# A change to a kernel

A Trainium2 kernel in raw Bass. Each change is traced through the code before it is run; then its result is given, and at the end why.

## The inputs

From the reference program:

~~~python
D_MODEL = 1024
BATCH = 1
SEQ = 512
DEPTH = 1
SB_HEADS = 8
SB_HEAD_DIM = 64
SB_WIDTH = SB_HEADS * SB_HEAD_DIM
SB_BLOCK = 128
GLA_HEADS = 4
GLA_DK = 64
GLA_DV = 128
GLA_KW = GLA_HEADS * GLA_DK
GLA_VW = GLA_HEADS * GLA_DV
GLA_RANK = 16
GLA_TAU = 16.0
GLA_CHUNK = 64
D_FF = 2816
CONV_WIDTH = 3
EPS = 1e-6
IN_SIZES = (SB_WIDTH, SB_WIDTH, SB_WIDTH,
            GLA_KW, GLA_KW, GLA_VW, GLA_VW,
            GLA_RANK,
            D_MODEL, D_MODEL)
IN_TOTAL = sum(IN_SIZES)
DEPTH_2 = 2
GRID_W = 64
POOL_WINDOWS = (2, 4, 8, 16)
N_POOL_GROUPS = 4
POOL_GROUP_DIM = D_MODEL // 8
POOL_DIM = N_POOL_GROUPS * POOL_GROUP_DIM
ATT_HEADS = 8
ATT_KV_HEADS = 2
ATT_HEAD_DIM = D_MODEL // 16
ATT_Q_DIM = ATT_HEADS * ATT_HEAD_DIM
ATT_KV_DIM = ATT_KV_HEADS * ATT_HEAD_DIM
Q_BLOCK = 128
ROPE_THETA = 10000.0
EVEN_IN_DIM = POOL_DIM + ATT_Q_DIM + 2 * ATT_KV_DIM
EVEN_MIX_DIM = POOL_DIM + ATT_Q_DIM
MLSTM_HEADS = 8
MLSTM_QK_DIM = D_MODEL // 16
N_GATES = 4 * MLSTM_HEADS
def setup_inputs(seed=0):
    out = dict(first_inputs(seed))
    for name, value in second_inputs(seed + 1).items():
        if name != "x":
            out[name + "_2"] = value
    return out
def setup_inputs(seed=0):
    import zlib
    import numpy as np
    out = dict(_drawn_inputs(seed))
    spreads = {}
    factors = {'norm_mix_g': 2.862,
     'b_gate': 8.0,
     'b_alpha': 3.321,
     'gla_norm_g': 7.572,
     'norm_ffn_g': 3.556,
     'conv_b': 8.0,
     'ev_b_pool_2': 5.955,
     'ev_q_gain_2': 8.0,
     'ev_k_gain_2': 8.0,
     'od_conv_b_2': 24.249}
    for name, (base, spread) in spreads.items():
        noise = np.random.default_rng([zlib.crc32(name.encode()), seed]).standard_normal(out[name].shape)
        drawn = base * np.exp(spread * noise) if base else spread * noise
        out[name] = __import__('jax').numpy.asarray(drawn.astype(out[name].dtype))
    for name, factor in factors.items():
        out[name] = (out[name] * factor).astype(out[name].dtype)
    return out
~~~

## The kernel

This version passes the check below. Parts that the changes do not touch are left out, as marked.

~~~python
from contextlib import ExitStack
import math
import numpy as np
import concourse.bass as bass
from concourse import mybir
F = mybir.dt.float32
R = mybir.dt.float32r
ALU = mybir.AluOpType
ACT = mybir.ActivationFunctionType
AX_X = mybir.AxisListType.X
P = 128
T = 512
TB = T // P
D = 1024
KT = D // P
FF = 2816
HALF = FF // P // 2
# ... lines 18 to 20 left out
SB_H, SB_D = 8, 64
# ... lines 22 to 53 left out
C0, KIND, COUNT = {}, {}, {}
_c = 0
for _name, _k, _cnt in STAGES:
    C0[_name], KIND[_name], COUNT[_name] = _c, _k, _cnt
# ... lines 58 to 67 left out
def build(nc, xT, w2048, w1024, w1408, ada, c_d, par_d, cst_d, gla_d, rope_d, pool_d, outT):
    with ExitStack() as ctx:
        def sb(name, shape, dt=F):
            return ctx.enter_context(nc.sbuf_tensor(name, shape, dt))
        def sem(name):
            return ctx.enter_context(nc.semaphore(name))
        h = sb("h", [P, KT, T])
        xh, xl = sb("xh", [P, KT, T], R), sb("xl", [P, KT, T], R)
        raw = sb("raw", [P, 2, 2048])
        wh, wl = sb("wh", [P, 2, 2048], R), sb("wl", [P, 2, 2048], R)
        zh, zl = sb("zh", [P, HALF, T], R), sb("zl", [P, HALF, T], R)
# ... lines 79 to 85 left out
        arena = sb("arena", [P, 32, T])
        pairs = ctx.enter_context(nc.psum_tensor("pairs", [P, 4, T], F))
        aux = ctx.enter_context(nc.psum_tensor("aux", [P, 4, T], F))
        def pc(name, i=0, n=1):
            return par[:, PAR_COLS[name][0] + i:PAR_COLS[name][0] + i + n]
# ... lines 91 to 94 left out
        raw_full = [sem("raw_full0"), sem("raw_full1")]
        hi_done, lo_done = sem("hi_done"), sem("lo_done")
        mm_done = sem("mm_done")
        drained = sem("drained")
        consts, par_in = sem("consts"), sem("par_in")
        x_in = [sem(f"x_in{i}") for i in range(4)]
        ones_in = sem("ones_in")
        half_in = [sem("half_in0"), sem("half_in1")]
        half_hi, half_lo = sem("half_hi"), sem("half_lo")
        HW = 1024
        stored = sem("stored")
        def chunk_loop(eng, stage, body, lo=0, hi=None):
            c0 = C0[stage]
            c, end = c0 + lo, c0 + (COUNT[stage] if hi is None else hi)
            while c < end and c < 2:
                body(c, c % 2, c - c0)
                c += 1
            pairs_n = (end - c) // 2
            if pairs_n > 1:
                with eng.Fori(0, pairs_n) as i:
                    body(i * 2 + c, c % 2, i * 2 + (c - c0))
                    body(i * 2 + (c + 1), (c + 1) % 2, i * 2 + (c + 1 - c0))
            elif pairs_n == 1:
                body(c, c % 2, c - c0)
                body(c + 1, (c + 1) % 2, c + 1 - c0)
            c += 2 * pairs_n
            if c < end:
                body(c, c % 2, c - c0)
# ... lines 123 to 125 left out
        def s(name):
            if name not in S:
                S[name] = sem(name)
            return S[name]
# ... lines 130 to 132 left out
        NORM_TO = {"n_mix": "sb_q", "n_ffn": "up0", "n_final": "pool_u", "n_e2": "e_up0", "n_o1": "ml_qk",
                   "n_o2": "o_up0"}
        NORM_OF_STAGE = {stage: name for name, stage in NORM_AFTER.items() if stage}
# ... lines 136 to 138 left out
        sq_zero, zeroed = s("sq_zero"), s("zeroed")
        sq_done, sq_acc = s("sq_done"), s("sq_acc")
        sq_sum = s("sq_sum")
        rstd_done = s("rstd_done")
        u_hi, u_ready, u_free = s("u_hi"), s("u_ready"), s("u_free")
# ... lines 144 to 148 left out
        SQ_ACC = arena[:, 26, :]
        GQ_SQ = [arena[:, 8, :], arena[:, 9, :]]
        GQ_ACC = arena[:, 15, :]
        RSTD = arena[:, 30, :]
# ... lines 153 to 171 left out
        def tile_act(a, name, k, slot):
            n = NORM_OF[name]
            if not (is_static(k) and k < 2):
                a.wait_ge(sq_acc, k + (KT * n - 1))
            elif n:
                a.wait_ge(sq_sum, n)
            tile = h[:, bass.ds(k, 1), :].rearrange("p a t -> p (a t)")
            a.activation(SQ[slot], tile, ACT.Square).then_inc(sq_done, 1)
            if name == "n_final":
                if not (is_static(k) and k < 2):
                    a.wait_ge(gq_acc, k - 1)
                else:
                    a.wait_ge(gsc_done, 1)
                a.activation(GQ_SQ[slot], tile, ACT.Square, scale=pc_at("norm_final", k)).then_inc(gq_done, 1)
            elif name == "n_o1" and is_static(k) and k < 2:
                a.wait_ge(mod_done, 4)
            a.activation(u_of(name)[0][:, bass.ds(k, 1), :].rearrange("p a t -> p (a t)"), tile, ACT.Copy,
                         scale=gain_at(name, k)).then_inc(u_hi, 1)
        def square_zero(v, name):
            n = NORM_OF[name]
            if n:
                v.wait_ge(sq_sum, n)
            v.memset(SQ_ACC, 0.0).then_inc(sq_zero, 1)
            v.wait_ge(sq_zero, n + 1)
        def tile_dve(v, name, k, slot):
            n = NORM_OF[name]
            v.wait_ge(sq_done, k + (KT * n + 1))
            if not (is_static(k) and k < 1):
                v.wait_ge(sq_acc, k + KT * n)
            v.tensor_tensor(SQ_ACC, SQ_ACC, SQ[slot], ALU.add).then_inc(sq_acc, 1)
            if name == "n_final":
                v.wait_ge(gq_done, k + 1)
                if not (is_static(k) and k < 1):
                    v.wait_ge(gq_acc, k)
                v.tensor_tensor(GQ_ACC, GQ_ACC, GQ_SQ[slot], ALU.add).then_inc(gq_acc, 1)
            v.wait_ge(u_hi, k + (KT * n + 1))
# ... lines 208 to 251 stand in the diff
            if name == "n_final":
                a.activation(RBOTH, LNV, ACT.Exp, scale=-1.0).then_inc(f_r1, 1)
                a.activation(RSTD, LNV, ACT.Exp, scale=-0.5).then_inc(f_r1, 1)
                a.wait_ge(f_step, 2)
                a.activation(LN2, LN2, ACT.Ln, scale=1.0 / D, bias=pc("eps")).then_inc(f_step, 1)
                a.wait_ge(f_step, 4)
                a.activation(RSTD_PS, LN2, ACT.Exp, scale=-0.5).then_inc(s("norm_ln"), 1)
                a.activation(RBOTH, LN2, ACT.Exp, scale=-0.5).then_inc(rstd_done, 1)
            else:
                a.activation(RSTD_PS, LNV, ACT.Exp, scale=-0.5).then_inc(s("norm_ln"), 1)
                a.activation(RSTD, LNV, ACT.Exp, scale=-0.5).then_inc(rstd_done, 1)
            c0 = C0[NORM_TO[name]]
            if NORM_TO[name] in ADA_OF:
                ada_first(a, NORM_TO[name])
            for k in range(KT):
                a.wait_ge(xn_done, KT * n + k + 1)
                if name in SHIFTED:
                    if k < KT - 1:
                        a.wait_ge(u_free, (KT - 1) * SHIFTED[name] + k + 1)
                    else:
                        a.wait_ge(mm_done, c0 + 1)
                    a.activation(xh[:, k, :], XN[:, k % 2, :], ACT.Identity, bias=shift_at(name, k)).then_inc(xh_done, 1)
                else:
                    a.activation(xh[:, k, :], XN[:, k % 2, :], ACT.Copy).then_inc(xh_done, 1)
                if k == 2 and name in SHIFTED:
# ... lines 277 to 283 stand in the diff
            n = NORM_OF[name]
            p.wait_ge(ones_in, 16)
            if n:
                p.wait_ge(rstd_done, n)
            p.wait_ge(sq_acc, KT * (n + 1))
            p.matmul(aux[:, 0, :], cm("ones"), SQ_ACC, start=True, stop=True).then_inc(sq_sum, 1)
            if name == "n_final":
                p.wait_ge(gq_acc, KT)
                p.matmul(aux[:, 2, :], cm("ones"), GQ_ACC, start=True, stop=True).then_inc(f_step, 1)
        def shift_pe(p, name, slot):
            p.wait_ge(sh_lo, SHIFTED[name] + 1)
            for k in range(KT):
                for w in (wh, wl):
                    mm = p.matmul(aux[0:2, 1, 0:256], shs[:, k, :], w[:, slot, k * 256:(k + 1) * 256],
                                  start=(k == 0 and w is wh), stop=(k == KT - 1 and w is wl),
                                  skip_group_check=True)
            mm.then_inc(sh_mm, 1)
        def shift_sum_pe(p, name):
            p.wait_ge(sh_row, SHIFTED[name] + 1)
            for m in range(2):
# ... lines 304 to 321 stand in the diff
                    p.matmul(pairs[:, 2 * slot + m, :], wh[:, slot, at:at + P], uh[:, k, :], start=(k == 0), stop=False)
                    p.matmul(pairs[:, 2 * slot + m, :], wl[:, slot, at:at + P], uh[:, k, :], start=False, stop=False)
                    mm = p.matmul(pairs[:, 2 * slot + m, :], wh[:, slot, at:at + P], ul[:, k, :], start=False,
                                  stop=(k == KT - 1))
                if k < KT - 1:
                    if name in SHIFTED:
# ... lines 328 to 334 stand in the diff
            if name in SHIFTED:
                shift_sum_pe(p, name)
        def renorm_dve(v, name):
            n, c = NORM_OF[name], C0[NORM_TO[name]]
            slot = c % 2
            both = pairs[:, 2 * slot:2 * slot + 2, :]
# ... lines 341 to 350 stand in the diff
                v.tensor_tensor(both, both, rstd, ALU.mult).then_inc(rn_step, 1)
                v.wait_ge(sh_mm, 2 * q + 2)
                v.tensor_copy(wsh[:, :], aux[:, 1, 256:258]).then_inc(sh_sum, 1)
                v.wait_ge(rn_step, q + 1)
                v.wait_ge(sh_sum, q + 1)
                if name == "n_final":
                    for m in range(2):
                        ins = v.tensor_scalar(UP[:, m, PAD:PAD + T], pairs[:, 2 * slot + m, :], wsh[:, m:m + 1], None,
                                              ALU.add)
                        if m == 0:
                            ins.then_inc(renormed, 1)
                    ins.then_inc(drained, 1)
                    return
                for m in range(2):
# ... lines 365 to 370 stand in the diff
                v.wait_ge(sh_hi, SHIFTED[name] + 1)
                v.tensor_tensor(shs[:, :, 1], shift_at(name, 0, KT), shs[:, :, 0].bitcast(F), ALU.subtract
                                ).then_inc(sh_lo, 1)
            if name == "n_final":
                v.wait_ge(f_r1, 1)
                v.wait_ge(f_step, 1)
                v.tensor_tensor(LN2, aux[:, 2, :], RBOTH, ALU.mult).then_inc(f_step, 1)
# ... lines 378 to 383 stand in the diff
                        v.wait_ge(x_ready, KT * n + k - 1)
                    v.scalar_tensor_tensor(XN[:, k % 2, :], h[:, k, :], gain_at(name, k), RSTD_PS, ALU.mult, ALU.mult
                                           ).then_inc(xn_done, 1)
                if k:
                    v.wait_ge(xh_done, KT * n + k)
                    src, dst = XN[:, (k - 1) % 2, :], xl[:, k - 1, :]
                    hi = xh[:, k - 1, :].bitcast(F)
                    if name in SHIFTED:
                        v.scalar_tensor_tensor(dst, src, shift_at(name, k - 1), hi, ALU.add, ALU.subtract
# ... lines 393 to 400 stand in the diff
            if not (is_static(c) and c < 2):
                a.wait_ge(mm_done, c - 1)
            a.activation(wh[:, slot, :], raw[:, slot, :], ACT.Copy).then_inc(hi_done, 1)
        def linear_pe(p, stage, ready=None, norm=None, lo=0, hi=None, mid=None):
# ... lines 405 to 418 stand in the diff
                            at = k * 256 + m * P
                            mm = p.matmul(pairs[:, 2 * slot + m, :], w[:, slot, at:at + P], (xh, xl)[part][:, k, :],
                                          start=(k == 0 and w is wh and part == 0), stop=(k == KT - 1 and part == 1))
                mm.then_inc(mm_done, 1)
# ... lines 423 to 429 stand in the diff
                    p.wait_ge(hid_done, l + (UP_N[stage] * HALF - 1))
                else:
                    p.wait_ge(drained, c - 1)
                src = (zh, zl) if stage in ("att_out", "ml_out") else (xh, xl)
                if kind in ("F", "KV"):
                    for m in range(2 if kind == "F" else 1):
# ... lines 436 to 445 left out
                if kind in ("T", "KV"):
                    n = 256 if kind == "T" else P
                    for tb in range(TB):
# ... lines 449 to 454 left out
                        for k in range(KT):
                            if in_halves and tb == 0 and k == KT // 2:
                                p.wait_ge(lo_done, c + 1)
# ... lines 458 to 462 left out
                if kind in ("S", "B", "D"):
                    src = (xh, xl) if kind == "S" else (zh, zl)
                    tiles = {"S": [range(KT)], "B": [range(4), range(4, 8)], "D": [range(HALF)]}[kind]
                    for m, ks in enumerate(tiles):
                        for k in ks:
                            for w, part in passes:
                                mm = p.matmul(pairs[:, 2 * slot + m, :], w[:, slot, k * P:(k + 1) * P],
                                              src[part][:, k, :],
                                              start=(k == ks[0] and w is wh and part == 0),
                                              stop=(k == ks[-1] and part == 1))
# ... lines 473 to 479 stand in the diff
                halves = stage in HALF_OF
                src = (zh, zl) if kind in ("B", "D") or stage in ("att_out", "ml_out") else (xh, xl)
                tiles = {"F": [range(KT)] * 2, "B": [range(4), range(4, 8)], "D": [range(HALF)]}[kind]
                for m, ks in enumerate(tiles):
                    for k in ks:
                        if m == 0 or kind == "B":
                            p.wait_ge(*ready(k))
                        if stage == "out" and m == 0 and k == KT // 2:
                            p.wait_ge(lo_done, c + 1)
                        at = k * 256 + m * P if kind == "F" else k * P
                        for w, part in passes:
                            mm = p.matmul(pairs[:, 2 * slot + m, :], w[:, slot, at:at + P], src[part][:, k, :],
                                          start=(k == ks[0] and w is wh and part == 0),
                                          stop=(k == ks[-1] and part == 1))
# ... lines 494 to 500 stand in the diff
            elif stage in UP_N:
                chunk_loop(p, stage, body, hi=2)
                chunk_loop(p, stage, body, lo=2)
            elif ready:
                chunk_loop(p, stage, first_z, hi=1)
                chunk_loop(p, stage, body, lo=1)
            else:
                chunk_loop(p, stage, body, lo=lo, hi=hi)
        def hi_only(a, stage):
            last = 1 if end_of(stage) == N_CHUNKS else 0
            norm = NORM_OF_STAGE.get(stage)
            lo = 1 if KIND[stage] == "D" else 0
            def body(c, slot, l):
                if not (KIND[stage] == "D" and is_static(l) and l == 0):
                    hi_part(a, c + 1, 1 - slot)
                if norm and KIND[stage] == "D":
                    if is_static(l) and l == 0:
                        return
                    a.wait_ge(drained, c)
                    tile_act(a, norm, l - 1, 1 - slot)
                elif norm:
                    a.wait_ge(res_half, l + (HALF_OF[stage] + 1))
                    tile_act(a, norm, l * 2, 0)
                    a.wait_ge(drained, c + 1)
                    tile_act(a, norm, l * 2 + 1, 1)
            if norm:
                chunk_loop(a, stage, body, hi=3)
                chunk_loop(a, stage, body, lo=3, hi=COUNT[stage] - last)
                if KIND[stage] == "D":
                    a.wait_ge(drained, end_of(stage))
                    tile_act(a, norm, KT - 1, (end_of(stage) - 1) % 2)
            else:
                chunk_loop(a, stage, body, lo=lo, hi=COUNT[stage] - last)
        def drain_copy(v, stage, dst, scale=1.0, lo=0):
            def body(c, slot, l):
                v.wait_ge(mm_done, c + 1)
                src = pairs[:, 2 * slot:2 * slot + 2, :]
                if KIND[stage] == "T":
                    src = src.rearrange("p b (t n) -> p (b t) n", n=256)
                v.tensor_scalar(dst(l), src, scale, None, ALU.mult).then_inc(drained, 1)
            chunk_loop(v, stage, body, lo=lo)
        def drain_residual(v, stage, gate=None):
            norm = NORM_OF_STAGE.get(stage)
            def add(l, ps):
# ... lines 545 to 548 left out
            def body(c, slot, l, before=True):
                if KIND[stage] == "D":
                    v.wait_ge(mm_done, c + 1)
                    add(l, pairs[:, 2 * slot:2 * slot + 1, :]).then_inc(drained, 1)
# ... lines 553 to 556 left out
                else:
                    v.wait_ge(mm_half, l + (HALF_OF[stage] + 1))
                    add(l * 2, pairs[:, 2 * slot:2 * slot + 1, :]).then_inc(res_half, 1)
                    if before:
                        tile_dve(v, norm, l * 2 - 1, 1)
                    v.wait_ge(mm_done, c + 1)
                    add(l * 2 + 1, pairs[:, 2 * slot + 1:2 * slot + 2, :]).then_inc(drained, 1)
# ... lines 564 to 587 left out
        def up_open_act(a, stage):
            slot = C0[stage] % 2
            a.wait_ge(renormed, NORM_OF[NORM_INTO[stage]])
            if stage == "up0":
                a.activation(apad[slot][:, 2:T + 2], pairs[:, 2 * slot, :], ACT.Copy).then_inc(a_copied, 1)
            else:
                a.activation(ACTV[:, slot, :], pairs[:, 2 * slot, :], ACT.Silu).then_inc(act_done, 1)
# ... lines 595 to 597 left out
        def up_act(a, stage):
# ... lines 599 to 602 left out
            def body(c, slot, l, ahead=True, open_=True):
                f = l + n0
                if open_:
                    a.wait_ge(mm_done, c + 1)
                if first:
                    if open_:
                        a.activation(apad[slot][:, 2:T + 2], pairs[:, 2 * slot, :], ACT.Copy).then_inc(a_copied, 1)
# ... lines 610 to 613 left out
                else:
                    if open_:
                        a.activation(ACTV[:, slot, :], pairs[:, 2 * slot, :], ACT.Silu).then_inc(act_done, 1)
# ... lines 617 to 620 left out
                a.activation(zh[:, bass.ds(l, 1), :], HID[:, slot:slot + 1, :], ACT.Copy).then_inc(hid_hi, 1)
# ... lines 622 to 632 left out
        def up_dve(v, stage):
# ... lines 634 to 636 left out
            def body(c, slot, l):
                f = l + n0
                if first:
                    v.wait_ge(a_copied, f + 1)
                    w = lambda tap: pc_at("conv_w", l + (tap * 22 + half))
                    v.tensor_scalar(CONV[:, slot, :], apad[slot][:, 0:T], w(0), pc_at("conv_b", l + half),
                                    ALU.mult, ALU.add).then_inc(conv_step, 1)
                    v.wait_ge(conv_step, f * 2 + 1)
                    v.scalar_tensor_tensor(CONV[:, slot, :], apad[slot][:, 1:T + 1], w(1), CONV[:, slot, :],
                                           ALU.mult, ALU.add).then_inc(conv_step, 1)
                    v.wait_ge(conv_step, f * 2 + 2)
                    v.scalar_tensor_tensor(CONV[:, slot, :], apad[slot][:, 2:T + 2], w(2), CONV[:, slot, :],
                                           ALU.mult, ALU.add).then_inc(conv_done, 1)
# ... lines 650 to 653 left out
                v.tensor_tensor(zl[:, bass.ds(l, 1), :], HID[:, slot:slot + 1, :],
                                zh[:, bass.ds(l, 1), :].bitcast(F), ALU.subtract).then_inc(drained, 1)
# ... lines 656 to 671 left out
        def ada_load(sp, stage, slot, l):
            for i in range(ADA_OF[stage][1]):
                A, at = ada_at(stage, slot, l, i)
                if not (is_static(A) and A < ADA_SLOTS):
                    sp.wait_ge(ada_done, A - (ADA_SLOTS - 1))
                sp.dma_start(ada_raw[:, at, :], ada[bass.ds(A, 1), :, :].rearrange("a p n -> p (a n)")
                             ).then_inc(ada_full[at], 16)
        def ada_dve(v, stage, slot, l):
            for i in range(ADA_OF[stage][1]):
                A, at = ada_at(stage, slot, l, i)
                v.wait_ge(ada_full[at], A * 4 + (16 - 4 * at))
                v.scalar_tensor_tensor(ada_raw[:, at, :], ada_raw[:, at, :], 1.0, cond_row[:, :], ALU.mult, ALU.mult,
                                       accum_out=mod_raw[:, bass.ds(A, 1)]).then_inc(ada_done, 1)
# ... lines 685 to 692 left out
        SBQ, SBK = arena[:, 0:4, :], arena[:, 4:8, :]
# ... lines 694 to 1058 left out
        def gla_act(a):
# ... lines 1060 to 1078 left out
            def hi(l):
# ... lines 1080 to 1112 left out
        def gla_dve(v):
# ... lines 1114 to 1135 left out
            def scaled(j):
                for hd in (2 * j, 2 * j + 1):
                    v.wait_ge(g_rs, hd + 1)
                    if j:
                        v.wait_ge(z_lo, 4 + hd - 1)
                    t = G_T[:, hd % 2, :]
                    v.scalar_tensor_tensor(t, aux[:, hd % 2, :], pc("gla_g", hd), G_RS[:, hd % 2, :], ALU.mult, ALU.mult
                                           ).then_inc(g_t1, 1)
                    v.wait_ge(g_t1, hd + 1)
                    v.tensor_tensor(t, t, GR[hd], ALU.mult).then_inc(g_t2, 1)
                for hd in (2 * j, 2 * j + 1):
                    v.wait_ge(z_hi, 4 + hd + 1)
                    v.tensor_tensor(zl[:, 4 + hd, :], G_T[:, hd % 2, :], zh[:, 4 + hd, :].bitcast(F), ALU.subtract
                                    ).then_inc(z_lo, 1)
# ... lines 1150 to 1238 left out
        def pool_u_dve(v, l):
# ... lines 1240 to 1247 left out
            for g in (2 * l, 2 * l + 1):
                done = sum(i + 2 for i in range(g))
# ... lines 1250 to 1385 left out
        def kv_pe(p, m, k0=0, k1=KT):
            slot = C_KV % 2
            if m == 0 and k0 == 0:
                p.wait_ge(lo_done, C_KV + 1)
# ... lines 1390 to 1395 left out
            if k1 == KT:
                mm.then_inc(mm_done if m else kv_half, 1)
# ... lines 1398 to 1478 left out
        def front_act(a):
# ... lines 1480 to 1492 left out
            a.wait_ge(mm_done, C_KV + 1)
            a.activation(A_VT, V_BANK, ACT.Copy).then_inc(drained, C_KV + 1 - C_Q)
            a.wait_ge(v_turned, 1)
            a.activation(AV, V_TURN.rearrange("p (b n) -> p b n", n=P), ACT.Copy).then_inc(v_copied, 1)
        def att_act(a):
# ... lines 1498 to 1505 left out
            def copy_t(n):
# ... lines 1507 to 1511 left out
                a.activation(APT[n // 2 % 2][:, :, (n % 2) * P:(n % 2 + 1) * P],
                             aux[:, 0:2, :].rearrange("p j (s t) -> p (j s) t", t=P), ACT.Copy).then_inc(e_tc, 1)
            def out_hi(pr):
                a.wait_ge(valued, 2 * (pr + 1))
                a.activation(zh[:, 4 + pr, :], aux[:, 2 + pr % 2, :], ACT.Copy).then_inc(z_hi, 1)
# ... lines 1517 to 1545 left out
        def att_dve(v):
# ... lines 1547 to 1557 left out
            for n in range(AN):
# ... lines 1559 to 1566 left out
                ins.then_inc(e_pn, 1)
                if n == 0:
                    pool_lo_dve(v, 2)
                    pool_lo_dve(v, 3)
                    rope_k_dve(v, 1)
                if 4 <= n < 4 + KT:
                    v.scalar_tensor_tensor(h[:, n - 4, :], h[:, n - 4, :], pc("norm_final", n - 4), RSTD, ALU.mult,
                                           ALU.mult).then_inc(s("h_final"), 1)
                if n % TB == 2 and n > 2:
                    out_lo(n // TB - 1)
            out_lo(ATT_H // 2 - 1)
        flat = arena[:, :, :].rearrange("p a b -> p (a b)")
        MVX = flat[:, 0:TB * ML_H * 129].rearrange("p (b h n) -> p b h n", b=TB, n=129)
        MQK = arena[:, 9:17, :]
        CPAD = [arena[:, 17 + 2 * i:19 + 2 * i, :].rearrange("p a b -> p (a b)")[:, 0:T + 4] for i in range(4)]
        CO = aux[:, 0:4, :]
        m_conv, m_silu = sem("m_conv"), sem("m_silu")
        def conv5_dve(v):
# ... lines 1585 to 1589 left out
            def body(c, slot, l):
                if is_static(l) and l == 0:
                    v.wait_ge(renormed, NORM_OF["n_o1"])
                v.wait_ge(mm_done, c + 1)
# ... lines 1594 to 1598 left out
                for m in range(2):
# ... lines 1600 to 1605 left out
                    for tap in range(1, 5):
# ... lines 1607 to 1612 left out
                        v.scalar_tensor_tensor(out, src0, w(tap), src1, ALU.mult, ALU.add).then_inc(m_conv, 1)
# ... lines 1614 to 1631 left out
        def v_drain(v, l):
# ... lines 1633 to 1636 left out
            v.wait_ge(mm_done, c + 1)
# ... lines 1638 to 1641 left out
        def rows_dve(v):
            b = pairs[:, 2 * (C_G % 2), :]
            r40 = lambda n: rows[n][0:GROW, :]
            v.wait_ge(mm_done, C_G + 1)
            v.tensor_scalar(r40("gi"), b[0:GROW, :], pc("gate_b", 0)[0:GROW], None, ALU.add).then_inc(m_gate, 1)
            v.tensor_scalar(r40("gf"), b[64:64 + GROW, :], pc("gate_b", 1)[64:64 + GROW], -1.0,
                            ALU.add, ALU.mult).then_inc(drained, 1)
# ... lines 1649 to 1653 left out
        def scans_dve(v):
# ... lines 1655 to 1666 left out
            v.tensor_tensor(r40("u"), r40("gi"), r40("sum"), ALU.add).then_inc(m_row, 1)
# ... lines 1668 to 1672 left out
            v.tensor_tensor(r40("m"), r40("mx"), r40("sum"), ALU.subtract).then_inc(m_row, 1)
# ... lines 1674 to 1685 left out
        def em_act(a):
            a.wait_ge(m_row, M_ROW["floor"])
            a.activation(rows["m"][0:GROW, :], rows["m"][0:GROW, :], ACT.Exp, scale=-1.0).then_inc(m_em, 1)
# ... lines 1689 to 1716 left out
        def ml_load_out(sp):
            sp.wait_ge(m_row, M_ROW["neg"])
            for d in range(2):
                sp.dma_start(mx_rows[:, d, :], rows["mx"][32 * d:32 * d + ML_H, :]).then_inc(mx_out, 16)
            sp.wait_ge(mx_out, 32)
        def ml_load(sp, first, last):
            for hf in range(first, last):
                pr, half = hf // 2, hf % 2
                if hf >= 2:
                    sp.wait_ge(k_ar, 2 * (hf - 1))
                for j in range(2):
                    sp.dma_start(arena[:, 24 + 2 * (hf % 2) + j, :].rearrange("p (d t) -> p d t", d=2),
                                 mx_rows[2 * pr + j:2 * pr + j + 1, :, half * 2 * P:(half + 1) * 2 * P]
                                 .to_broadcast([P, 2, 2 * P])).then_inc(mx_full[hf % 2], 16)
# ... lines 1731 to 1799 left out
        def ml_act(a):
# ... lines 1801 to 1805 left out
            for n in range(MN + 2):
# ... lines 1807 to 1816 left out
                if n >= 2:
# ... lines 1818 to 1823 left out
                    a.activation(M_RS[q % 2], M_MS[q % 2], ACT.Ln, scale=1.0 / P, bias=pc("eps")).then_inc(k_ln, 1)
                    a.wait_ge(k_ln, q + 1)
                    a.activation(M_RS[q % 2], M_RS[q % 2], ACT.Exp, scale=-0.5).then_inc(k_rs, 1)
# ... lines 1827 to 1838 left out
        def ml_dve(v):
# ... lines 1840 to 1845 left out
            for n in range(1, MN + 2):
                if n < MN:
                    ml_weighted_dve(v, n)
                if n >= 2:
                    q = n - 2
                    v.wait_ge(k_t1, q + 1)
                    for j in range(2):
                        t = MH[q % 3][:, j, :]
                        v.scalar_tensor_tensor(t, pv_bank(q)[:, j, 129:129 + P], M_RC[q % 3][:, j, 1:2], t,
                                               ALU.mult, ALU.add).then_inc(k_hs, 1)
# ... lines 1856 to 1872 left out
        def ml_o_act(a):
            def body(c, slot, l):
                hi_part(a, c + 1, 1 - slot)
                a.wait_ge(mm_done, c + 1)
# ... lines 1877 to 1880 left out
                a.activation(zh[:, bass.ds(l * 2, 2), :], OV[:, 2 * slot:2 * slot + 2, :], ACT.Copy).then_inc(z_hi, 1)
            chunk_loop(a, "ml_o", body)
        def ml_o_dve(v):
            def body(c, slot, l):
# ... lines 1885 to 1891 left out
                v.tensor_tensor(zl[:, bass.ds(l * 2, 2), :], OV[:, 2 * slot:2 * slot + 2, :],
                                zh[:, bass.ds(l * 2, 2), :].bitcast(F), ALU.subtract).then_inc(drained, 1)
# ... lines 1894 to 1899 left out
        def _(sp):
            sp.dma_start(par[:, :], par_d).then_inc(par_in, 16)
            def x_load(i):
                sp.dma_start(h[:, 2 * i:2 * i + 2, :], xT[:, 2 * i * T:(2 * i + 2) * T]
                             .rearrange("p (k t) -> p k t", t=T)).then_inc(x_in[i], 16)
            x_load(0)
            for stage, kind, _ in STAGES:
                w = WIDTH[kind]
                if stage == "g_q":
                    sp.wait_ge(drained, end_of("sb_q"))
                    sp.dma_start(G_CST[:, 0:GLA_W], gla_d).then_inc(gla_in, 16)
                def body(c, slot, l):
# ... lines 1912 to 1926 stand in the diff
                    sp.dma_start(raw[:, slot, 0:w], streams[w][bass.ds(l + ROW0[stage], 1), :, :]
                                 .rearrange("a p n -> p (a n)")).then_inc(raw_full[slot], 16)
                if stage == "ml_o":
                    ml_load_out(sp)
                    ml_load(sp, 0, 2)
                    chunk_loop(sp, stage, body, hi=2)
                    ml_load(sp, 2, MN // 2)
# ... lines 1934 to 1936 left out
                else:
                    chunk_loop(sp, stage, body, hi=2)
                    if stage == "out":
                        sp.wait_ge(drained, end_of("branch"))
                    else:
                        sp.wait_ge(z_lo, 16)
# ... lines 1943 to 1945 left out
            for k in range(KT):
                sp.wait_ge(drained, C0["o_down1"] + k + 1)
                sp.dma_start(outT[:, k * T:(k + 1) * T], h[:, k, :]).then_inc(stored, 16)
            sp.wait_ge(stored, 16 * KT)
        @block.gpsimd
        def _(g):
            for stage, kind, _ in STAGES:
                w = WIDTH[kind]
                def body(c, slot, l):
# ... lines 1955 to 1961 stand in the diff
                        g.tensor_tensor(wl[:, 1, HW:2 * HW], raw[:, 1, HW:2 * HW], wh[:, 1, HW:2 * HW].bitcast(F),
                                        ALU.subtract).then_inc(lo_done, 1)
                        return
                    g.wait_ge(hi_done, c + 1)
                    g.tensor_tensor(wl[:, slot, 0:w], raw[:, slot, 0:w], wh[:, slot, 0:w].bitcast(F), ALU.subtract
                                    ).then_inc(lo_done, 1)
                def body_halves(c, slot, l):
                    g.wait_ge(hi_done, c + 1)
                    for at, done in ((0, half_lo), (HW, lo_done)):
                        g.tensor_tensor(wl[:, slot, at:at + HW], raw[:, slot, at:at + HW],
                                        wh[:, slot, at:at + HW].bitcast(F), ALU.subtract).then_inc(done, 1)
# ... lines 1973 to 1975 left out
                elif stage == "ml_o":
                    ml_gpsimd(g)
                    chunk_loop(g, stage, body)
                else:
                    chunk_loop(g, stage, body)
        @block.scalar
        def _(a):
            first_act(a)
# ... lines 1984 to 1990 stand in the diff
            hi_only(a, "out")
            norm_act(a, "n_ffn", mid=lambda: up_open_act(a, "up0"))
            for i in range(2):
                up_act(a, f"up{i}")
                hi_only(a, f"down{i}")
# ... lines 1996 to 2019 left out
            hi_only(a, "ml_out")
            norm_act(a, "n_o2", mid=lambda: up_open_act(a, "o_up0"))
            for i in range(2):
                up_act(a, f"o_up{i}")
                hi_only(a, f"o_down{i}")
        @block.vector
# ... lines 2026 to 2032 stand in the diff
            branch_dve(v)
            v.wait_ge(cond_done, 1)
            drain_residual(v, "out")
# ... lines 2036 to 2040 left out
            for i in range(2):
                up_dve(v, f"up{i}")
                if i == 1:
                    mod_dve(v, 0)
                    v.wait_ge(mod_done, 2)
                    v.tensor_tensor(gsc[:, :], pc("norm_final", 0, KT), mod[:, 0, 8:16], ALU.mult).then_inc(gsc_done, 1)
# ... lines 2047 to 2075 left out
            drain_residual(v, "ml_out", gate_col(1, 16))
            norm_dve(v, "n_o2")
            for i in range(2):
                up_dve(v, f"o_up{i}")
# ... lines 2080 to 2087 stand in the diff
            linear_pe(p, "out", lambda k: (drained, C0["branch"] + k + 1))
            for i in range(2):
                linear_pe(p, f"up{i}", norm="n_ffn" if i == 0 else None)
                linear_pe(p, f"down{i}", lambda k: (drained, C0[f"up{i}"] + k + 1))
            front_pe(p)
            att_pe(p)
            linear_pe(p, "att_out", lambda k: (z_lo, 8 + k + 1))
            for i in range(2):
                linear_pe(p, f"e_up{i}", norm="n_e2" if i == 0 else None)
                linear_pe(p, f"e_down{i}", lambda k: (drained, C0[f"e_up{i}"] + k + 1))
# ... lines 2098 to 2111 left out
            linear_pe(p, "ml_out", lambda k: (drained, C0["ml_o"] + k // 2 + 1))
            for i in range(2):
                linear_pe(p, f"o_up{i}", norm="n_o2" if i == 0 else None)
                linear_pe(p, f"o_down{i}", lambda k: (drained, C0[f"o_up{i}"] + k + 1))
# ... lines 2116 to 2140 left out
def pool_reciprocals():
    t = np.arange(T)
    rows = []
    for w in (2, 4, 8, 16):
        lo, hi = np.clip(t - w // 2, 0, T), np.clip(t + w - w // 2, 0, T)
# ... lines 2146 to 2150 left out
    at = np.cumsum([0, 512, 512, 512, 256, 256, 512, 512, 16, 1024, 1024])
# ... lines 2152 to 2224 left out
~~~

## The check

Each version is built for the chip and then run in the instruction-level simulator with its race detector on. The run must end, and the outputs must be finite and agree with the reference within bounds. A version can fail by a data race, a semaphore race, a deadlock, NaN or inf, wrong values, a read of memory that it has not written, or a refusal by the build. The simulator fills memory that was never written with NaN and refuses most reads of bytes that still belong to an earlier tile.

## Change 1, to the kernel above

~~~diff
--- before.py
+++ after.py
@@ -208,44 +208,63 @@
             uh, ul = u_of(name)
             v.scalar_tensor_tensor(ul[:, bass.ds(k, 1), :], h[:, bass.ds(k, 1), :], gain_at(name, k),
                                    uh[:, bass.ds(k, 1), :].bitcast(F), ALU.mult, ALU.subtract).then_inc(u_ready, 1)
+        FSQ = [aux[:, 2, :], aux[:, 3, :]]
+        QW = HW // 2
         def first_act(a):
+            def scaled(k):
+                a.wait_ge(x_in[k // 2], 16)
+                a.activation(zh[:, k, :], h[:, k, :], ACT.Copy, scale=pc("norm_mix", k)).then_inc(u_hi, 1)
+            for at, to, done in ((0, QW, half_in[0]), (QW, HW, half_in[0]), (HW, 2 * HW, raw_full[0])):
+                a.dma_start(raw[:, 0, at:to], w2048[0:1, :, at:to].rearrange("a p n -> p (a n)")).then_inc(done, 16)
+            a.preload_act_table_set("natural_log_exp_and_others")
             a.wait_ge(par_in, 16)
+            for i in range(2):
+                a.wait_ge(half_in[0], 16 * (i + 1))
+                a.activation(wh[:, 0, i * QW:(i + 1) * QW], raw[:, 0, i * QW:(i + 1) * QW], ACT.Copy).then_inc(half_hi, 1)
+                scaled(i)
+            other_half(a, 0)
+            for k in range(2, KT):
+                scaled(k)
+            a.wait_ge(half_in[1], 16)
+            a.activation(wh[:, 1, 0:HW], raw[:, 1, 0:HW], ACT.Copy).then_inc(half_hi, 1)
+            other_half(a, 1)
             for k in range(KT):
-                a.wait_ge(x_in[k // 2], 16)
-                tile_act(a, "n_mix", k, k % 2)
-                if k == 0:
-                    first_half(a, 0)
-                if k == 1:
-                    other_half(a, 0)
-            first_half(a, 1)
-            other_half(a, 1)
-        def first_half(a, c):
-            a.wait_ge(half_in[c], 16)
-            a.activation(wh[:, c, 0:HW], raw[:, c, 0:HW], ACT.Copy).then_inc(half_hi, 1)
+                if k >= 2:
+                    a.wait_ge(sq_acc, k - 1)
+                a.activation(FSQ[k % 2], h[:, k, :], ACT.Square).then_inc(sq_done, 1)
         def other_half(a, c):
             a.wait_ge(raw_full[c], 16)
             a.activation(wh[:, c, HW:2 * HW], raw[:, c, HW:2 * HW], ACT.Copy).then_inc(hi_done, 1)
         def first_dve(v):
+            v.memset(WARM, 0.0)
+            square_zero(v, "n_mix")
             v.wait_ge(par_in, 16)
-            square_zero(v, "n_mix")
             for k in range(KT):
-                tile_dve(v, "n_mix", k, k % 2)
-                if k == 0:
-                    v.wait_ge(half_hi, 1)
-                    v.tensor_tensor(wl[:, 0, 0:HW], raw[:, 0, 0:HW], wh[:, 0, 0:HW].bitcast(F), ALU.subtract
+                if k < 2:
+                    at = slice(k * QW, (k + 1) * QW)
+                    v.wait_ge(half_hi, k + 1)
+                    v.tensor_tensor(wl[:, 0, at], raw[:, 0, at], wh[:, 0, at].bitcast(F), ALU.subtract
                                     ).then_inc(half_lo, 1)
-                if k == 1:
+                if k == 2:
                     v.wait_ge(hi_done, 1)
                     v.tensor_tensor(wl[:, 0, HW:2 * HW], raw[:, 0, HW:2 * HW], wh[:, 0, HW:2 * HW].bitcast(F),
                                     ALU.subtract).then_inc(lo_done, 1)
+                v.wait_ge(u_hi, k + 1)
+                v.scalar_tensor_tensor(zl[:, k, :], h[:, k, :], pc("norm_mix", k), zh[:, k, :].bitcast(F),
+                                       ALU.mult, ALU.subtract).then_inc(u_ready, 1)
+            for k in range(KT):
+                v.wait_ge(sq_done, k + 1)
+                if k:
+                    v.wait_ge(sq_acc, k)
+                v.tensor_tensor(SQ_ACC, SQ_ACC, FSQ[k % 2], ALU.add).then_inc(sq_acc, 1)
         def norm_act(a, name, mid=None):
             n = NORM_OF[name]
-            if n:
-                ahead = C0[NORM_TO[name]] + 1
-                hi_part(a, ahead, ahead % 2)
+            ahead = C0[NORM_TO[name]] + (1 if n else 2)
+            hi_part(a, ahead, ahead % 2)
             if name in SHIFTED:
                 a.activation(shs[:, :, 0], shift_at(name, 0, KT), ACT.Copy).then_inc(sh_hi, 1)
-            a.preload_act_table_set("natural_log_exp_and_others")
+            if n:
+                a.preload_act_table_set("natural_log_exp_and_others")
             a.wait_ge(sq_sum, n + 1)
             a.activation(LNV, aux[:, 0, :], ACT.Ln, scale=1.0 / D, bias=pc("eps")).then_inc(s("norm_ln"), 1)
             a.wait_ge(s("norm_ln"), 2 * n + 1)
@@ -277,7 +296,7 @@
                     a.wait_ge(sh_mm, 2 * SHIFTED[name] + 1)
                     a.activation(shr[:, :], aux[0:2, 1, 0:256], ACT.Copy).then_inc(sh_row, 1)
                 if k == 4:
-                    hi_part(a, c0 + 2, c0 % 2)
+                    hi_part(a, ahead + 1, (ahead + 1) % 2)
                     if mid:
                         mid()
         def norm_sum_pe(p, name):
@@ -304,18 +323,36 @@
                 mm = p.matmul(aux[:, 1, 256 + m:257 + m], shr[:, m * P:(m + 1) * P], cm("ones")[0:2, 0:1],
                               start=True, stop=True, skip_group_check=True)
             mm.then_inc(sh_mm, 1)
+        WARM = arena[:, 28, :]
+        def first_pe(p):
+            p.wait_ge(sq_zero, 1)
+            for _ in range(5):
+                p.matmul(pairs[:, 2, :], WARM[:, 0:P], WARM, start=True, stop=True)
+            for c in range(2):
+                for k in range(KT):
+                    if c == 0 and k < 4:
+                        p.wait_ge(half_lo, k // 2 + 1)
+                    elif c and k < 4:
+                        p.wait_ge(half_lo, 3)
+                    else:
+                        p.wait_ge(lo_done, c + 1)
+                    p.wait_ge(u_ready, k + 1)
+                    for m in range(2):
+                        at = k * 256 + m * P
+                        for w, u in ((wh, zh), (wl, zh), (wh, zl)):
+                            mm = p.matmul(pairs[:, 2 * c + m, :], w[:, c, at:at + P], u[:, k, :],
+                                          start=(k == 0 and w is wh and u is zh), stop=(k == KT - 1 and u is zl))
+                    if k == KT - 1:
+                        mm.then_inc(mm_done, 1)
+                    if c == 1 and k == 1:
+                        norm_sum_pe(p, "n_mix")
         def norm_first_pe(p, name):
             n, c = NORM_OF[name], C0[NORM_TO[name]]
             slot = c % 2
             uh, ul = u_of(name)
-            if c:
-                p.wait_ge(lo_done, c + 1)
-                p.wait_ge(drained, c - 1)
+            p.wait_ge(lo_done, c + 1)
+            p.wait_ge(drained, c - 1)
             for k in range(KT):
-                if c == 0 and k == 0:
-                    p.wait_ge(half_lo, 1)
-                if c == 0 and k == KT // 2:
-                    p.wait_ge(lo_done, 1)
                 p.wait_ge(u_ready, KT * n + k + 1)
                 for m in range(2):
                     at = k * 256 + m * P
@@ -328,7 +365,7 @@
                         mm.then_inc(u_free, 1)
                 else:
                     mm.then_inc(mm_done, 1)
-                if k == (2 if c else 4):
+                if k == 2:
                     norm_sum_pe(p, name)
                 if k == 5 and name in SHIFTED:
                     shift_pe(p, name, slot)
@@ -341,10 +378,7 @@
             rstd = (RBOTH if name == "n_final" else RSTD).rearrange("p (a t) -> p a t", a=1).to_broadcast([P, 2, T])
             v.wait_ge(rstd_done, n + 1)
             v.wait_ge(mm_done, c + 1)
-            if name == "n_mix":
-                v.scalar_tensor_tensor(SBQ[:, 0:2, :], both, SB_D ** -0.5, rstd, ALU.mult, ALU.mult
-                                       ).then_inc(drained, 1)
-            elif name == "n_ffn":
+            if name == "n_ffn":
                 v.tensor_tensor(both, both, rstd, ALU.mult).then_inc(renormed, 1)
             else:
                 q = SHIFTED[name]
@@ -365,6 +399,12 @@
                     out = pairs[:, 2 * slot + m, :]
                     ins = v.tensor_scalar(out, out, wsh[:, m:m + 1], None, ALU.add)
                 ins.then_inc(renormed, 1)
+        def first_renorm(v, c):
+            rstd = RSTD.rearrange("p (a t) -> p a t", a=1).to_broadcast([P, 2, T])
+            v.wait_ge(rstd_done, 1)
+            v.wait_ge(mm_done, c + 1)
+            v.scalar_tensor_tensor(SBQ[:, 2 * c:2 * c + 2, :], pairs[:, 2 * c:2 * c + 2, :], SB_D ** -0.5, rstd,
+                                   ALU.mult, ALU.mult).then_inc(drained, 1)
         def norm_dve(v, name):
             n = NORM_OF[name]
             if name in SHIFTED:
@@ -378,6 +418,8 @@
                 v.wait_ge(f_step, 3)
                 v.tensor_tensor(LN2, LN2, LNV, ALU.add).then_inc(f_step, 1)
             v.wait_ge(s("norm_ln"), 2 * n + 2)
+            if name == "n_mix":
+                first_renorm(v, 0)
             for k in range(KT + 1):
                 if k < KT:
                     if k >= 2:
@@ -393,8 +435,10 @@
                                                ).then_inc(x_ready, 1)
                     else:
                         v.tensor_tensor(dst, src, hi, ALU.subtract).then_inc(x_ready, 1)
-                if k == 5:
+                if k == 5 and n:
                     renorm_dve(v, name)
+                elif k == 5:
+                    first_renorm(v, 1)
             v.wait_ge(x_ready, KT * (n + 1))
         def hi_part(a, c, slot):
             a.wait_ge(raw_full[slot], c * 8 + (16 if slot == 0 else 8))
@@ -405,14 +449,9 @@
             kind = KIND[stage]
             passes = ((wh, 0), (wl, 0), (wh, 1))
             def second(c, slot, l):
-                if c > 1:
-                    p.wait_ge(lo_done, c + 1)
-                    p.wait_ge(drained, c - 1)
+                p.wait_ge(lo_done, c + 1)
+                p.wait_ge(drained, c - 1)
                 for k in range(KT):
-                    if c == 1 and k == 0:
-                        p.wait_ge(half_lo, 2)
-                    if c == 1 and k == KT // 2:
-                        p.wait_ge(lo_done, 2)
                     p.wait_ge(x_ready, KT * NORM_OF[norm] + k + 1)
                     for m in range(2):
                         for w, part in passes:
@@ -423,7 +462,7 @@
             def body(c, slot, l):
                 in_halves = stage == "ml_v" and is_static(l) and l == 0
                 if in_halves:
-                    p.wait_ge(half_lo, 4)
+                    p.wait_ge(half_lo, 5)
                 else:
                     p.wait_ge(lo_done, c + 1)
                 if stage in UP_N and not (is_static(l) and l < 2):
@@ -473,7 +512,7 @@
                 mm.then_inc(mm_done, 1)
             def first_z(c, slot, l):
                 if stage == "out":
-                    p.wait_ge(half_lo, 3)
+                    p.wait_ge(half_lo, 4)
                 else:
                     p.wait_ge(lo_done, c + 1)
                 p.wait_ge(drained, c - 1)
@@ -494,7 +533,10 @@
                     if halves and m == 0:
                         mm.then_inc(mm_half, 1)
                 mm.then_inc(mm_done, 1)
-            if norm is not None:
+            if norm == "n_mix":
+                chunk_loop(p, stage, second, hi=1)
+                chunk_loop(p, stage, body, lo=1)
+            elif norm is not None:
                 norm_first_pe(p, norm)
                 chunk_loop(p, stage, second, lo=1, hi=2)
                 chunk_loop(p, stage, body, lo=2)
@@ -1912,15 +1954,15 @@
                     if not (is_static(c) and c < 2):
                         sp.wait_ge(lo_done, c - 1)
                     else:
-                        sp.dma_start(raw[:, slot, 0:HW], w2048[c:c + 1, :, 0:HW].rearrange("a p n -> p (a n)")
-                                     ).then_inc(half_in[c], 16)
-                        sp.dma_start(raw[:, slot, HW:2 * HW], w2048[c:c + 1, :, HW:2 * HW]
-                                     .rearrange("a p n -> p (a n)")).then_inc(raw_full[slot], 16)
                         if c == 0:
                             for i in range(1, 4):
                                 x_load(i)
+                        else:
+                            sp.dma_start(raw[:, slot, 0:HW], w2048[c:c + 1, :, 0:HW].rearrange("a p n -> p (a n)")
+                                         ).then_inc(half_in[c], 16)
+                            sp.dma_start(raw[:, slot, HW:2 * HW], w2048[c:c + 1, :, HW:2 * HW]
+                                         .rearrange("a p n -> p (a n)")).then_inc(raw_full[slot], 16)
                             sp.dma_start(cst[:, 0:P], cst_d[:, 0:P]).then_inc(ones_in, 16)
-                        else:
                             sp.dma_start(cst[:, P:], cst_d[:, P:]).then_inc(consts, 16)
                             sp.dma_start(cond_row[:, :], c_d.to_broadcast([P, D])).then_inc(cond_in, 16)
                         return
@@ -1955,7 +1997,8 @@
                     if is_static(c) and c == 0:
                         return
                     if is_static(c) and c == 1:
-                        g.wait_ge(half_hi, 2)
+                        g.wait_ge(lo_done, 1)
+                        g.wait_ge(half_hi, 3)
                         g.tensor_tensor(wl[:, 1, 0:HW], raw[:, 1, 0:HW], wh[:, 1, 0:HW].bitcast(F), ALU.subtract
                                         ).then_inc(half_lo, 1)
                         g.wait_ge(hi_done, 2)
@@ -1984,7 +2027,7 @@
             norm_act(a, "n_mix")
             a.wait_ge(cond_in, 16)
             a.activation(cond_row[:, :], cond_row[:, :], ACT.Silu).then_inc(cond_done, 1)
-            hi_only(a, "sb_k")
+            hi_part(a, 4, 0)
             sb_act(a)
             gla_act(a)
             branch_act(a)
@@ -2026,7 +2069,6 @@
         def _(v):
             first_dve(v)
             norm_dve(v, "n_mix")
-            drain_copy(v, "sb_q", lambda l: SBQ[:, bass.ds(l * 2, 2), :], SB_D ** -0.5, lo=1)
             drain_copy(v, "sb_k", lambda l: SBK[:, bass.ds(l * 2, 2), :])
             sb_dve(v)
             gla_dve(v)
@@ -2080,8 +2122,8 @@
                 drain_residual(v, f"o_down{i}", gate_col(1, 40))
         @block.tensor
         def _(p):
-            linear_pe(p, "sb_q", norm="n_mix")
-            linear_pe(p, "sb_k")
+            first_pe(p)
+            linear_pe(p, "sb_k", norm="n_mix")
             sb_pe(p)
             gla_pe(p)
             linear_pe(p, "branch", lambda k: (z_lo, k + 1))
~~~

### Trace

1. The hunks in order.
- `FSQ` names aux banks 2 and 3, and `QW` is 512.
- `first_act` issues three DMAs of chunk 0 from the scalar queue: two on `half_in[0]`, one on `raw_full[0]`. It writes the first half of wh slot 0 in quarters, zh through `scaled`, and FSQ squares later.
- `first_dve` zeroes WARM and SQ_ACC, writes wl slot 0 in pieces and zl, then sums the squares.
- `norm_act` sets `ahead` to 2 for n_mix and converts `ahead + 1` at k == 4.
- `first_pe` is new: five WARM matmuls into pairs bank 2, then chunks 0 and 1 over zh/zl, with `norm_sum_pe` at c == 1, k == 1.
- `norm_first_pe` and `second` lose their chunk 0 and 1 cases.
- `first_renorm` replaces the n_mix drain and the sb_q `drain_copy`.
- The `half_lo` constants go 4 to 5 (ml_v) and 3 to 4 (out).
- `linear_pe` sends n_mix through `second` for sb_k.
- SP no longer loads chunk 0, and the constants move into the c == 1 branch.
- gpsimd waits for `lo_done` 1 and `half_hi` 3.
- `hi_part(a, 4, 0)` replaces `hi_only(a, "sb_k")`.

2. Chunk 0's loads: `for at, to, done in ((0, QW, half_in[0]), (QW, HW, half_in[0]), (HW, 2 * HW, raw_full[0]))`, each with `then_inc(done, 16)`. No wait stands between them, so DMA A (raw columns 0:512) and DMA B (512:1024) are in flight together on one semaphore. The reader for i = 0 is `a.wait_ge(half_in[0], 16)`, then an activation reading `raw[:, 0, 0:QW]`. Must A have landed when the value is 16? The Trainium skill's DMA page says a DMA adds its 16 in parts as each participating engine finishes, completion is not FIFO per issuing engine, and two in-flight DMAs sharing a semaphore let an earlier wait pass on the later DMA's parts. With 128 partitions each uses 16 engines. If 15 engines have finished A and one of those has finished B, the value is 16 while one engine's share of A is missing. This wait can be met by different increments.

3. Does anything else order A before that read? ACT passes `par_in`, which is SP's DMA of par. The `x_in` waits concern h. For i = 0 nothing but `half_in[0]` guards A. For i = 1 the value 32 is the full total, so B is safe there, but the first read has already been issued. The finding stands. The printed older loads use one semaphore per transfer in flight: `x_in` has four entries, `half_in` had one DMA per entry, and `stored` is awaited only at its total.

4. raw_full[0] counts: one DMA gives 16, and `other_half(a, 0)` waits 16. SP's chunk 2 load waits `lo_done` 1, which follows `hi_done` 1, which follows the wait on 16. `hi_part(a, 2, 0)` waits 2*8+16 = 32, exactly two loads. No overlap here.

5. half_hi and half_lo: ACT increments half_hi twice for slot 0's quarters and once for chunk 1, giving 3. DVE makes half_lo 1 and 2. gpsimd waits `lo_done` 1, which DVE raises after both, then makes it 3. PE waits 1 for k = 0, 1, 2 for k = 2, 3 and 3 for chunk 1. Are the columns right? k = 0, 1 use columns 0:512 and k = 2, 3 use 512:1024, matching the quarters. The later constants rise by one with the extra increment.

6. Deadlock around the late squares: PE at c = 1, k = 1 waits for `sq_acc` 8 inside `norm_sum_pe`. DVE needs `sq_done`, so ACT must leave `other_half(a, 1)`. That needs half_in[1] and raw_full[1], which SP issues without waits. DVE's first loop needs `hi_done` 1 at k = 2, made by ACT before `scaled(2)`. Neither side needs mm_done here, so the chain ends.

7. FSQ banks: ACT writes bank 2 at k = 0, bank 3 at k = 1, and at k = 2 waits `sq_acc` 1, when DVE has finished bank 2. At k = 7 it waits 6, and square 5 was the last use of bank 3. DVE adds only after `sq_done` k+1, and each add waits for the preceding one. DVE takes one PSUM input. The writes are fp32. No collision arises.

8. WARM: DVE memsets arena 28 with no increment, then SQ_ACC with `sq_zero`. Can PE read WARM early? The skill calls VectorE's queue strict FIFO, and the increment belongs to the later memset's completion. The operands are 128 and 512 fp32 columns, output one bank. Bank 2 is restarted by chunk 1's `start` on the same PE queue. What else aliases arena 28 is in left-out lines, so later reuse is not settled in detail.

9. The squares and u are reordered, so are zh and zl safe? `scaled(k)` waits x_in and writes zh; DVE waits `u_hi` k+1 and writes zl; PE waits `u_ready` k+1. Both matmul operands are float32r. Each bank's group starts at k = 0 with wh/zh and stops at k = 7 with zl; `norm_sum_pe` writes aux bank 0, outside the open group's bank.

10. norm_act: `hi_part(a, 2, 0)` waits mm_done 1, and PE chunk 0 has by then finished with wh slot 0. `hi_part(a, 3, 1)` waits mm_done 2. `hi_part(a, 4, 0)` waits mm_done 3, made by `second` for c = 2. That `second` waits lo_done 3 and drained 1; drained 1 comes from `first_renorm(v, 0)`, which waits rstd_done 1 and mm_done 1. Body c = 3 waits drained 2, supplied at k == 5 by `first_renorm(v, 1)`. x_ready advances meanwhile, so there is no cycle.

11. first_renorm writes SBQ 0:2 and 2:4, covering the rows formerly drained; the drained total after sb_q is still 2. `sq_done`, `sq_acc` and `u_ready` each still end n_mix at 8, so later offsets hold.

12. Weighing: on the printed lines the counts, banks and values agree. The remaining fault is step 2's wait for 16 on `half_in[0]` while two DMAs that each add 16 are unordered. It is the very first weight wait, and a detector that checks which increments can satisfy a wait meets it on every schedule. The same hole could be named a data race on `raw[:, 0, 0:QW]`, but the ambiguous wait is the direct form. The forecast is a semaphore race, with some chance that same-queue completions are treated as ordered and it passes.

Verdict before the run: it fails with a semaphore race (chance of passing: 20 in 100).

### Result

The version failed with a semaphore race.

~~~text
SemaphoreRace: Activation (I-1158) waits for semaphore $113 half_in0 >= 16, which can be met by Activation (I-1152) (incremented it to 16) and also by Activation (I-1153) (incremented it to 32): on hardware the wait may pass after either.
~~~

## Trying a fix

Step 2 found it: I-1158 is the first quarter's wait for 16 on `half_in0`, I-1152 the load of columns 0:512, I-1153 the load of 512:1024. The second load needs another semaphore; `stored`, otherwise raised only by the final output stores, can carry it.

~~~diff
--- before.py
+++ after.py
@@ -215,10 +215,10 @@
                 a.wait_ge(x_in[k // 2], 16)
                 a.activation(zh[:, k, :], h[:, k, :], ACT.Copy, scale=pc("norm_mix", k)).then_inc(u_hi, 1)
-            for at, to, done in ((0, QW, half_in[0]), (QW, HW, half_in[0]), (HW, 2 * HW, raw_full[0])):
+            for at, to, done in ((0, QW, half_in[0]), (QW, HW, stored), (HW, 2 * HW, raw_full[0])):
                 a.dma_start(raw[:, 0, at:to], w2048[0:1, :, at:to].rearrange("a p n -> p (a n)")).then_inc(done, 16)
             a.preload_act_table_set("natural_log_exp_and_others")
             a.wait_ge(par_in, 16)
             for i in range(2):
-                a.wait_ge(half_in[0], 16 * (i + 1))
+                a.wait_ge((half_in[0], stored)[i], 16)
                 a.activation(wh[:, 0, i * QW:(i + 1) * QW], raw[:, 0, i * QW:(i + 1) * QW], ACT.Copy).then_inc(half_hi, 1)
                 scaled(i)
@@ -1989,5 +1989,5 @@
                 sp.wait_ge(drained, C0["o_down1"] + k + 1)
                 sp.dma_start(outT[:, k * T:(k + 1) * T], h[:, k, :]).then_inc(stored, 16)
-            sp.wait_ge(stored, 16 * KT)
+            sp.wait_ge(stored, 16 * (KT + 1))
         @block.gpsimd
         def _(g):
~~~

Each quarter now waits on a count that only its own load can reach. The output stores raise `stored` long after the second quarter's wait, ordered through `drained`, and the last wait rises to 144 for nine transfers, so no semaphore is added. Risks are an unprinted use of `stored`, and a hidden fault: `drained` reaches 2 earlier inside `norm_dve`, and SP's load of `G_CST` waits for it, while the arena's layout is in left-out lines. Chance of passing: 70 in 100.

The patched version passed the check.

The run confirms in the simulator (no chip run) that the patch cures the fault: the second quarter's load now raises `stored`, so each quarter's wait needs all of its own load. No overlap of the loads is given up. The worries over `G_CST` and over an unprinted use of `stored`, which rested on left-out lines, did not show. The try's "The second load needs another semaphore" is too strict: a wait for 32 on `half_in[0]` before the first quarter would also be safe, but the first conversion would then wait for both loads.

## Why change 1 failed

The rule is the Trainium skill's, from its DMA page: engines post their shares of a count separately, so a wait below the combined total of two DMAs in flight on one semaphore does not tell which bytes have landed. Before the change chunk 0's first half was one DMA, awaited at its whole 16. A chip could be harmed, with `wh` converted from bytes not yet landed: that page reports stale partitions from this on trn2 (not run here).

The trace in hindsight. The forecast was right. Step 2 decided it; step 3 found no other order before the read. One sentence in step 3 is false: "The printed older loads use one semaphore per transfer in flight". `ml_load` puts two DMAs (`for j in range(2)`) on one `mx_full[hf % 2]`; its waits are left out. `mx_out` also takes two, awaited at their total of 32. The finding did not rest on that sentence. Step 1's "the constants move into the c == 1 branch" is true only of the load of `cst[:, 0:P]`; the load of `cst[:, P:]` already stood in that branch.

Step 11's total of 2 for sb_q rests on the left-out `STAGES`, and step 8 leaves later reuse of the WARM bytes open. The patched version keeps the deadlock, bank and count arrangements of steps 4 to 11 and passes, which settles them for the simulator only. No second fault showed.

To carry over. Where several DMAs can be in flight on one semaphore, as after a load is split, check each wait below their combined total: an increment that the wait does not count must be ordered after the wait, or after the increments that the wait does count. Where that order is missing, give a piece that is consumed before the others land a semaphore on which it holds, or wait for the total.
